# A change to a kernel

A Trainium2 kernel in Tile. Each change is traced through the code before it is run; then its result is given, and at the end why.

## The inputs

From the reference program:

~~~python
D_MODEL = 1024
BATCH = 1
SEQ = 256
DEPTH = 1
DEC_BATCH = 1
DEC_SEQ = 2048
PAST_LEN = 128
GRID_W = 64
WIN_ROWS = 8
WIN_COLS = 16
NA_HEADS = 8
NA_HEAD_DIM = D_MODEL // 16
NA_WIDTH = NA_HEADS * NA_HEAD_DIM
F_GROUPS = 8
F_GROUP_DIM = D_MODEL // 16
F_WIDTH = F_GROUPS * F_GROUP_DIM
MIX_WIDTH = NA_WIDTH + F_WIDTH
IN_WIDTH = 4 * NA_WIDTH + 2 * F_WIDTH
Q_BLOCK_COLS = 16
N_COL_BLOCKS = GRID_W // Q_BLOCK_COLS
K_SLAB_COLS = 2 * Q_BLOCK_COLS
RMS_EPS = 1e-6
NEG_INF = -1e30
kernel_name = 'hybrid_na_fourier_encoder'
_drawn_inputs = setup_inputs
def setup_inputs(seed: int = 0) -> dict:
    key = jax.random.key(seed)
    ks = jax.random.split(key, 12)
    f32 = jnp.float32
    nrm = lambda k, shp: jax.random.normal(k, shp, f32)
    return {
        'x_prompt': nrm(ks[0], (BATCH, SEQ, D_MODEL)),
        'x_sample': nrm(ks[1], (DEC_BATCH, DEC_SEQ, D_MODEL)),
        'w_in': nrm(ks[2], (DEPTH, D_MODEL, IN_WIDTH)) * D_MODEL ** -0.5,
        'rpb': nrm(ks[3], (DEPTH, NA_HEADS, 2 * WIN_ROWS - 1, 2 * WIN_COLS - 1)) * 0.5,
        'w_fourier': nrm(ks[4], (DEPTH, F_WIDTH, F_WIDTH)) * F_WIDTH ** -0.5,
        'b_fourier': nrm(ks[5], (DEPTH, F_WIDTH)) * 0.01,
        'g_pre': 1.0 + 0.1 * nrm(ks[6], (DEPTH, D_MODEL)),
        'g_na': 1.0 + 0.1 * nrm(ks[7], (DEPTH, NA_WIDTH)),
        'g_f': 1.0 + 0.1 * nrm(ks[8], (DEPTH, F_WIDTH)),
        'w_out': nrm(ks[9], (DEPTH, MIX_WIDTH, D_MODEL)) * MIX_WIDTH ** -0.5,
        'g_post': 1.0 + 0.1 * nrm(ks[10], (DEPTH, D_MODEL)),
    }
def setup_inputs(seed=0):
    import zlib
    import numpy as np
    out = dict(_drawn_inputs(seed))
    spreads = {}
    factors = {'b_fourier': 7.811}
    for name, (base, spread) in spreads.items():
        noise = np.random.default_rng([zlib.crc32(name.encode()), seed]).standard_normal(out[name].shape)
        drawn = base * np.exp(spread * noise) if base else spread * noise
        out[name] = __import__('jax').numpy.asarray(drawn.astype(out[name].dtype))
    for name, factor in factors.items():
        out[name] = (out[name] * factor).astype(out[name].dtype)
    return out
~~~

## The kernel

This version passes the check below. Parts that the changes do not touch are left out, as marked.

~~~python
from collections import deque
from contextlib import ExitStack
import numpy as np
import concourse.bacc as bacc
import concourse.bass as bass
import concourse.tile as tile
from concourse import mybir
from concourse.bass_utils import run_bass_kernel_spmd
F32 = mybir.dt.float32
F32R = mybir.dt.float32r
AF = mybir.ActivationFunctionType
ALU = mybir.AluOpType
PSUM = bass.MemoryType.PSUM
DRAM = bass.MemoryType.DRAM
TP, TS = 256, 2048
T = TP + TS
D = 1024
KC = 8
NA = 512
EPS = 1e-6
BIG = 1e30
NCOL = 1168
NG = 13
NK = 16
BP = (3, 5)
WP = (7, 9, 11)
HALF = ((0, 28), (4, 8), (12, 16), (20, 24))
KW = (24, 32, 32, 24)
KC0 = (0, 8, 24, 40)
KP0 = (0, 8, 24, 32)
ORD = ((0, 1, 2, 3, 4, 5, 6, 7, 8, 9, 10), (7, 8, 9, 10, 0, 1, 2, 3, 4, 5, 6))
YB = 2
NS = 2
PB = 2
WB = 2
SQ = 288
VB = 3
MAN = {mybir.EngineType.Activation, mybir.EngineType.DVE, mybir.EngineType.Pool, mybir.EngineType.SP}
# ... lines 39 to 156 left out
def pbc(ap, n=128):
    return bass.AP(tensor=ap.tensor, offset=ap.offset, ap=[[0, n]] + [list(d) for d in ap.ap[1:]])
def mm3(nc, out, lh, ll, rh, rl, first, last):
    nc.tensor.matmul(out, lh, rh, start=first, stop=False)
    nc.tensor.matmul(out, lh, rl, start=False, stop=False)
    nc.tensor.matmul(out, ll, rh, start=False, stop=last)
def build(tc, A, O):
# ... lines 164 to 166 left out
    cst = es.enter_context(tc.tile_pool(name="cst", bufs=1))
    dr = es.enter_context(tc.tile_pool(name="dr", bufs=1, space=DRAM))
    qD = dr.tile([4, 128, T], F32, name="qD")
    kD = dr.tile([4, 128, T], F32, name="kD")
    vD = [dr.tile([32, w, 512], F32, name="vD%d" % i) for i, w in enumerate(KW)]
    vP = dr.tile([4, 4, 32, 512], F32, name="vP")
    zD = dr.tile([2, 512, T], F32, name="zD")
    ZD = dr.tile([128, 16, 512], F32, name="ZD")
    uD = dr.tile([TP, 512], F32, name="uD")
    vN, uN = [dr.tile([2, 32, 32, 512], F32, name=n) for n in ("vN", "uN")]
    sD = dr.tile([5, 128, 4, 512], F32, name="sD")
    xD = dr.tile([7, 128, 4, 512], F32, name="xD")
    oD = dr.tile([T, D], F32, name="oD")
    yD = dr.tile([2, 4, 128, T], F32, name="yD")
    woD = dr.tile([2, 2, 4, 128, D], F32, name="woD")
    tD = dr.tile([4, 128, 2, 1520], F32, name="tD")
    ident = cst.tile([128, 128], F32, name="ident")
    ones = cst.tile([128, 1], F32, name="ones")
    nc.vector.memset(ones, 1.0)
    epst = cst.tile([128, 1], F32, name="epst")
    nc.vector.memset(epst, EPS)
    gpre = cst.tile([128, KC], F32, name="gpre")
    gmix = cst.tile([128, KC], F32, name="gmix")
    bfs = cst.tile([128, 4], F32, name="bfs")
    invt = cst.tile([128, 18], F32, name="invt")
    invf = cst.tile([128, 18], F32, name="invf")
    inva = cst.tile([128, 18], F32, name="inva")
    dnyq = cst.tile([128, 2], F32, name="dnyq")
    cm = cst.tile([128, 80], F32, name="cm")[:, :64].rearrange("p (b x) -> p b x", b=2)
    pf = ExitStack()
    gp = es.enter_context(tc.tile_pool(name="gp", bufs=NG))
    ph = ExitStack()
    hp = ph.enter_context(tc.tile_pool(name="hp", bufs=1))
    st = ph.enter_context(tc.tile_pool(name="st", bufs=2))
    ps = es.enter_context(tc.tile_pool(name="ps", bufs=3, space=PSUM))
    mmc = [0]
    def mmt(n):
        x = mmc[0] % 5 > 2
        mmc[0] += 1
        return ps.tile([128, n], F32, tag="t" if x else "a", name="mm", bufs=2 if x else 3)
    onesq = hp.tile([128, 128], F32, name="onesq")
    csm = hp.tile([128, 80], F32, name="csm")
    rmask = hp.tile([128, 16], F32, name="rmask")
    ssq = hp.tile([128, 32], F32, name="ssq")
    nc.gpsimd.memset(onesq, 1.0)
    def gt(shape, dtype, name):
        return gp.tile(shape, dtype, tag="g", name=name)
    def load(shape, src, name):
        t = gt(shape, F32, name)
        nc.sync.dma_start(t, src)
        return t
    US = [128, 2, 512]
    BS = [128, KC, 128]
    W = {"v": [], "u": []}
    wt = []
    wn = [0]
    def k8(dtype, name, shape=(128, 4, 512)):
        return hp.tile(list(shape), dtype, tag="k8", name=name, bufs=NK)
    def chunk():
        if wn[0] % 4 == 0:
            wt.append(k8(F32R, "wc"))
        wn[0] += 1
        return wt[-1][:, (wn[0] - 1) % 4]
    def split_w(m, src, ks=range(2)):
        for k in ks:
            h, l = chunk(), chunk()
            g = gpre[:, len(W[m]):len(W[m]) + 1]
            nc.scalar.activation(h, src[:, k], AF.Copy, scale=g)
            nc.vector.scalar_tensor_tensor(out=l, in0=src[:, k], scalar=g, in1=h.bitcast(F32),
                                           op0=ALU.mult, op1=ALU.subtract)
            W[m].append((h, l))
    def fold_u(raw, t):
        gj = raw.rearrange("p k (g j) -> p k g j", j=64)
        hgs = t.rearrange("p k (h g s) -> p k h g s", h=2, s=32)
        for k in range(2):
            nc.scalar.copy(hgs[:, k, :, :, 0], gj[:, k, :, ::32].rearrange("p g h -> p h g"))
        for h, op in ((0, ALU.add), (1, ALU.subtract)):
            nc.gpsimd.tensor_tensor(out=hgs[:, :, h, :, 1:], in0=gj[:, :, :, 1:32], in1=gj[:, :, :, 63:32:-1], op=op)
    PL = [(None, b) for b in range(2)] + [(s, b) for s in range(NS) for b in range(2)]
    def xsrc(c):
        return A["xt"][c] if c < 2 else A["xs"][c - 2]
    def row_tile(c):
        s, b = PL[c]
        return c if s is None else 2 + 4 * b + s
    def xload(c):
        xs[c] = load(BS, xsrc(c), "xr")
    def x_split(c, ks=slice(0, 8), cast=nc.scalar.copy):
        if c not in xh:
            xh[c] = gt(BS, F32R, "xh"), gt(BS, F32R, "xl")
        h, l = xh[c][0][:, ks], xh[c][1][:, ks]
        if cast:
            cast(h, xs[c][:, ks])
        if cast == nc.vector.tensor_copy:
            return
        nc.vector.tensor_tensor(out=l, in0=xs[c][:, ks], in1=h.bitcast(F32), op=ALU.subtract)
    def rows_load(i):
        xm[i] = k8(F32, "xm", (128, 2, D))
        nc.sync.dma_start(xm[i], A["xm"][2 * i:2 * i + 2].rearrange("t p d -> p t d"))
    def rows_square(i):
        t = xm.pop(i)
        for x in range(2):
            nc.scalar.activation(t[:, x], t[:, x], AF.Square, accum_out=ssq[:, 2 * i + x:2 * i + x + 1])
    def row_scales(c0, n):
        t, y, s = [st.tile([128, 8], F32, tag="r" + x, name="r" + x, bufs=1)[:, :n] for x in "tys"]
        p = ssq[:, c0:c0 + n]
        nc.scalar.activation(t, p, AF.Ln, scale=1.0 / D, bias=epst)
        nc.scalar.activation(y, t, AF.Exp, scale=-0.5)
        nc.vector.tensor_scalar(s, p, -0.5 / D, -0.5 * EPS, ALU.mult, ALU.add)
        nc.vector.tensor_tensor(out=t, in0=y, in1=y, op=ALU.mult)
        nc.vector.tensor_tensor(out=t, in0=t, in1=s, op=ALU.mult)
        nc.vector.scalar_tensor_tensor(out=invt[:, c0:c0 + n], in0=t, scalar=1.5, in1=y, op0=ALU.add, op1=ALU.mult)
    def spread(p, c0, n):
        for x in range(n):
            nc.tensor.matmul(p[:, 128 * x:128 * x + 128], onesq, dg[c0][:, 128 * x:128 * x + 128], start=True, stop=True)
        dg.pop(c0)
    def diag(c0, n):
        dg[c0] = et("dg")
        for x in range(n):
            nc.scalar.activation(dg[c0][:, 128 * x:128 * x + 128], ident, AF.Copy, scale=invt[:, c0 + x:c0 + x + 1])
    ivp, dg = {}, {}
    def diag_group(sg):
        for b in range(2):
            diag(2 + 8 * sg + 4 * b, 4)
    def spread_group(sg):
        ivp[sg] = [ps.tile([128, 512], F32, tag="b", name="iv", bufs=2) for b in range(2)]
        for b in range(2):
            spread(ivp[sg][b], 2 + 8 * sg + 4 * b, 4)
    def p_mm(m, c, kps):
        if (m, c) not in acc:
            acc[m, c] = ps.tile([128, 512], F32, tag="b", name="mm", bufs=2) if (m, c) == ("u", 2) else mmt(512)
        xh_, xl_ = xh[c]
        for kk in range(2 * kps[0], 2 * kps[-1] + 2):
            mm3(nc, acc[m, c], xh_[:, kk], xl_[:, kk], W[m][kk][0], W[m][kk][1], kk == 0, kk == KC - 1)
    def vu_out(m, c):
        s, b = PL[c]
        o = st.tile([128, 512], F32, tag="f", name=m + "o", bufs=3)
# ... lines 303 to 314 left out
    def put_rows(m, sg, b, s, o):
        r = 16 * sg + 4 * s
        nc.sync.dma_start((vN if m == "v" else uN)[b, r:r + 4].rearrange("r c e -> (r c) e"), o)
    VC = ((0, 0, 0, 24, 0), (1, 0, 8, 24, 0), (1, 1, 0, 8, 24), (2, 0, 24, 8, 0), (2, 1, 0, 24, 8), (3, 1, 8, 24, 0))
    def v_copy(i):
        x, b, c0, n, d0 = VC[i]
        nc.sync.dma_start(vD[x][:, d0:d0 + n], vN[b][:, c0:c0 + n])
    uu_ = {}
    def u_load(n2):
        t = uu_[n2] = hp.tile([128, 2, 512], F32R, tag="vw", name="ut", bufs=3)
        for a in range(4):
            nc.sync.dma_start(t[32 * a:32 * a + 32, 1].bitcast(F32), uN[a // 2][:, 16 * (a % 2) + n2])
    def u_split(n2):
        t = uu_[n2]
        nc.scalar.copy(t[:, 0], t[:, 1].bitcast(F32))
        nc.vector.tensor_tensor(out=t[:, 1], in0=t[:, 1].bitcast(F32), in1=t[:, 0].bitcast(F32), op=ALU.subtract)
    def u_stage1(n2):
        t = uu_.pop(n2)
        pz = ps.tile([128, 512], F32, tag="b", name="pz", bufs=2)
        mm3(nc, pz, f1h, f1l, t[:, 0], t[:, 1], True, True)
        z = st.tile([128, 512], F32, tag="f", name="z", bufs=3)
        nc.scalar.copy(z, pz)
        nc.sync.dma_start(ZD[:, n2, :], z)
    nq = {}
    bnew = {}
    f_ = lambda t: t.bitcast(F32)
    def n_load(x):
        if type(x) is tuple:
            nq[x] = k8(F32, "nx")
            nc.sync.dma_start(nq[x], A["xq"][0, x[0], x[1]])
            return
        nx = [k8(F32, "nx") for kh in range(2)]
        for kh in range(2):
            for b in range(2):
                nq[x, kh, b] = nx[kh][:, 2 * b:2 * b + 2]
                nc.sync.dma_start(nq[x, kh, b], A["xq"][1, kh, b][:, 2 * x:2 * x + 2])
    def n_scale(x, kh, b, ks=range(4)):
        v_ = nq[kh, b] if x is None else nq[x, kh, b]
        for k in ks if x is None else range(2):
            kk = 4 * kh + 2 * (x or 0) + k
            nc.vector.scalar_tensor_tensor(out=v_[:, k], in0=v_[:, k], scalar=gpre[:, kk:kk + 1],
                                           in1=ivp[int(x is not None)][b], op0=ALU.mult, op1=ALU.mult)
    def n_put(x, j, kh, b):
        nc.sync.dma_start(xD[j, :, 2 * x:2 * x + 2], nq[x, kh, b])
    def n_diff(x, q):
        n = lambda kh, b: nq[x, kh, b]
        T2 = lambda o, i, j, op: nc.gpsimd.tensor_tensor(out=o, in0=i, in1=j, op=op)
        if q == 0:
            for j, kh, b in ((6, 1, 1), (0, 0, 0), (1, 1, 0)):
                n_put(x, j, kh, b)
            return
        j, o, i0, i1, op = ((4, (1, 1), (1, 1), (0, 1), ALU.subtract), (3, (0, 1), (0, 1), (0, 0), ALU.subtract),
                            (2, (0, 0), (1, 1), (0, 0), ALU.add), (5, (1, 0), (0, 0), (1, 0), ALU.subtract))[q - 1]
        T2(n(*o), n(*i0), n(*i1), op)
        n_put(x, j, *o)
    def n_sum(x):
        if x == 0:
            nq["t3"] = k8(F32, "nt")
        o, i0, i1, op = (("t3", (1, 1), (0, 1), ALU.subtract), ((0, 1), (0, 1), (0, 0), ALU.subtract),
                         ((0, 0), "t3", (0, 0), ALU.add), ((1, 0), (0, 0), (1, 0), ALU.subtract))[x]
        nc.vector.tensor_tensor(out=nq[o], in0=nq[i0], in1=nq[i1], op=op)
    def n_first(j):
        src = nq[((0, 0), (1, 0), (0, 0), (0, 1), "t3", (1, 0), (1, 1))[j]]
        h, l = bnew[0, j] = [k8(F32R, "x" + x) for x in "hl"]
        nc.scalar.copy(h, src)
        nc.vector.tensor_tensor(out=l, in0=src, in1=f_(h), op=ALU.subtract)
    def b_get(j):
        h, l = [k8(F32R, "x" + x) for x in "hl"]
        nc.sync.dma_start(l.bitcast(F32), xD[j])
        bnew[1, j] = h, l
    def b_split(j):
        h, l = bnew[1, j]
        nc.scalar.copy(h, l.bitcast(F32))
        (nc.gpsimd if j in BP else nc.vector).tensor_tensor(out=l, in0=l.bitcast(F32), in1=h.bitcast(F32),
                                                            op=ALU.subtract)
    RV, RU = [], []
    def r_sum(q):
        x, y = divmod(q, 2)
        o, i0, i1, op = ((RV[0], RV[0], RU[0], ALU.subtract), (RU[0], RU[0], RU[1], ALU.add),
                         (RU[1], RU[1], RV[0], ALU.subtract), (RV[1], RV[1], RU[1], ALU.subtract))[x]
        ks = slice(2 * y, 2 * y + 2)
        nc.vector.tensor_tensor(out=o[:, ks], in0=i0[:, ks], in1=i1[:, ks], op=op)
    def r_put(x):
        nc.sync.dma_start(sD[x], (RU[1], RV[0], RU[0], RU[1], RV[1])[x])
    op_ = {}
    def op_load(j):
        if j < 2:
            l = [load(US, A["wv"][j][:, 2 * x:2 * x + 2], "vr") for x in range(2)]
        else:
            l = [gt(US, F32R, "vl") for x in range(2)]
            for x in range(2):
                nc.sync.dma_start(f_(l[x]), sD[(3, 2, 1, 0, 4)[j - 2]][:, 2 * x:2 * x + 2])
        op_[j] = [None, l]
    def op_split(j):
        r = op_[j][1]
        h = op_[j][0] = [gt(US, F32R, "vh"), hp.tile([128, 2, 512], F32R, tag="vw", name="vh", bufs=3)]
        l = op_[j][1] = [gt(US, F32R, "vl") for x in range(2)] if j < 2 else r
        for x in range(2):
# ... lines 413 to 417 left out
            else:
                nc.scalar.copy(h[x], src)
                nc.vector.tensor_tensor(out=l[x], in0=src, in1=f_(h[x]), op=ALU.subtract)
    def et(name):
        return st.tile([128, 512], F32, tag="e", name=name, bufs=6)
    def vu(sg, S, hooks):
        seq = [(j, s) for j in range(3) for s in S]
        for x in range(0, len(S), 2):
            seq += [(j, s) for j in (3, 4, 5) for s in S[x:x + 2]]
        seq += [(6, s) for s in S]
        loads, splits = {2: ({0: (2, 3), 3: (4,), 4: (5,), 6: (6,)}, {2: 2, 4: 3, 6: 4, 8: 5, 10: 6}),
                         4: ({0: (2,), 2: (3,), 6: (4,), 9: (5,), 14: (6,)}, {4: 2, 8: 3, 12: 4, 14: 5, 20: 6})}[len(S)]
        uc, u4 = {}, {}
        for i, (j, s) in enumerate(seq):
# ... lines 432 to 444 left out
            if j == 0:
                uc[s] = et("uc")
                nc.scalar.copy(uc[s], p)
            elif j == 2:
                T2(uc[s], uc[s])
# ... lines 450 to 452 left out
            else:
                o = st.tile([128, 512], F32, tag="f", name="vuo", bufs=3)
# ... lines 455 to 459 left out
    def pair(i):
        return i if i < 8 else 15 - i
    ASRC = ((0, 0), (0, 1), 1, 0, (1, 0), (1, 1), (0, 1))
    def w_load(i):
        wr[i] = [load(BS, A["wz"][2 * pair(i) + x], "wr") for x in range(2)]
    def w_sums(i, last=False):
        h = lambda f, k: wr[i][f][:, 4 * k:4 * k + 4]
        T2 = lambda o, i, j, op: nc.gpsimd.tensor_tensor(out=o, in0=i, in1=j, op=op)
        if last:
            T2(h(0, 1), h(0, 1), wo[i][:, 1], ALU.subtract)
            return
        wo[i] = gt([128, 2, 4, 128], F32, "ws")
        T2(wo[i][:, 0], h(1, 0), h(1, 1), ALU.add)
        T2(wo[i][:, 1], wo[i][:, 0], h(0, 0), ALU.subtract)
        T2(h(1, 0), h(0, 0), h(1, 0), ALU.subtract)
    def a_split(i, j):
# ... lines 476 to 478 left out
        if pair(i) < 6:
            nc.scalar.copy(o[:, 0], src)
            nc.vector.tensor_tensor(out=o[:, 1], in0=src, in1=o[:, 0].bitcast(F32), op=ALU.subtract)
        else:
# ... lines 483 to 489 left out
    def b_raw(b):
        wh, wl = [gt(BS, F32R, "w" + x) for x in "hl"]
        src = wp_[b]
        if b < 12:
            nc.scalar.copy(wh, src)
            (nc.gpsimd if b in WP else nc.vector).tensor_tensor(out=wl, in0=src, in1=wh.bitcast(F32), op=ALU.subtract)
        else:
            nc.scalar.activation(wh, src, AF.Copy, scale=-0.125)
            nc.vector.scalar_tensor_tensor(out=wl, in0=src, scalar=-0.125, in1=wh.bitcast(F32), op0=ALU.mult,
                                           op1=ALU.subtract)
        wb[b] = wh, wl
    mt = []
    def t_load(x):
        mt.append(k8(F32, "mt", (128, 2048)))
        nc.sync.dma_start(mt[0][:, :1520], A["tr"][x])
    def t_mask(x, q):
        t = mt[0][:, :1520].rearrange("p (i x) -> p i x", x=80)
        if q == 0:
            nc.vector.tensor_tensor(out=t, in0=csm.unsqueeze(1).to_broadcast([128, 19, 80]), in1=t, op=ALU.subtract)
        else:
            nc.gpsimd.tensor_tensor(out=t[:, 8:], in0=t[:, 8:],
                                    in1=rmask[:, :11].unsqueeze(2).to_broadcast([128, 11, 80]), op=ALU.add)
    def t_store(x):
        pr, h = divmod(x, 2)
        nc.sync.dma_start(tD[pr][:, h], mt.pop()[:, :1520])
    man = ExitStack()
    man.enter_context(tc.manual_schedule(engines=MAN))
    hot = ps.tile([128, 128], F32, tag="c", name="hot", bufs=1)
    for i in range(9):
        nc.tensor.matmul(hot, onesq, onesq, start=True, stop=True)
    warm = cst.tile([128, 1], F32, name="warm")
    f1 = st.tile([128, 128], F32, name="f1", bufs=1)
    f1h = st.tile([128, 128], F32R, name="f1h", bufs=1)
    f1l = st.tile([128, 128], F32R, name="f1l", bufs=1)
    acc, xs, xh, xm = {}, {}, {}, {}
    raw = {}
    RV.extend(k8(F32, "rv") for x in range(2))
    RU.extend(k8(F32, "ru") for x in range(2))
    part = lambda a, kp: a[:, kp % 2 * 2:kp % 2 * 2 + 2]
    def x_part(c, kp, q=nc.sync):
        if kp == 0:
            xs[c] = gt(BS, F32, "xr")
        ks = slice(2 * kp, 2 * kp + 2)
        q.dma_start(xs[c][:, ks], xsrc(c)[:, ks])
    nc.sync.dma_start(RV[0][:, 0], A["wv"][0][:, 0])
    nc.scalar.dma_start(gpre, A["gpre"])
    x_part(0, 0, nc.scalar)
    nc.scalar.preload_act_table_set("natural_log_exp_and_others")
    nc.scalar.copy(warm, ones)
    nc.sync.dma_start(RV[0][:, 1], A["wv"][0][:, 1])
    x_part(1, 0)
    x_part(2, 0)
    for kp in range(4):
        ks = slice(2 * kp, 2 * kp + 2)
        v = part(RV[kp // 2], kp)
        if kp:
            nc.sync.dma_start(v, part(A["wv"][kp // 2], kp))
            for c in range(3):
                x_part(c, kp)
        if kp == 0:
            x_split(0, ks, nc.vector.tensor_copy)
        split_w("v", v[:, 0:1], (0,))
        x_split(0, ks, None if kp == 0 else nc.scalar.copy)
        split_w("v", v[:, 1:2], (0,))
        x_split(1, ks)
        x_split(2, ks)
    for x in range(4):
        raw[x] = load(US, A["wu"][x], "wr")
    def u_prep(x):
        u = part(RU[x // 2], x)
        fold_u(raw[x], u)
        split_w("u", u)
    nc.sync.dma_start(ident, A["ident"])
    rows_load(0)
    rows_load(1)
# ... lines 565 to 567 left out
    rows_load(3)
    for kp in range(4):
        for c in range(3):
            p_mm("v", c, (kp,))
    u_prep(1)
    xload(4)
# ... lines 574 to 583 left out
    for c in range(3):
        vu_out("v", c)
    nc.scalar.copy(f1h, f1)
    nc.vector.tensor_tensor(out=f1l, in0=f1, in1=f1h.bitcast(F32), op=ALU.subtract)
    for kp in range(4):
        for c in range(3):
            p_mm("u", c, (kp,))
    for i in (3, 2, 4):
        rows_square(i)
    row_scales(4, 6)
    wp_ = []
    def wz_load(n):
        for x in range(n):
            wp_.append(load(BS, A["wz"][len(wp_)], "wr"))
    for c in range(3):
        vu_out("u", c)
    def wo_load(x):
        wor[x] = load((128, D), A["wo"][x // 4, x % 4], "wr")
    def wo_split(x):
        w = wor.pop(x)
        g = gmix[:, x:x + 1]
        o = k8(F32R, "wo", (128, 2, D))
        nc.scalar.activation(o[:, 0], w, AF.Copy, scale=g)
        nc.vector.scalar_tensor_tensor(out=o[:, 1], in0=w, scalar=g, in1=f_(o[:, 0]), op0=ALU.mult, op1=ALU.subtract)
        for y in range(2):
            nc.sync.dma_start(woD[x // 4, y, x % 4], f_(o[:, y]))
    wor = {}
    for c in range(3, 6):
# ... lines 612 to 619 left out
        if c == 4:
# ... lines 621 to 625 left out
            for k in range(KC):
                for t in range(2):
                    ts = slice(128 * t, 128 * t + 128)
                    nc.vector.scalar_tensor_tensor(out=xp[:, k, ts], in0=xs[t][:, k], scalar=gpre[:, k:k + 1],
                                                   in1=ivt[:, ts], op0=ALU.mult, op1=ALU.mult)
            nc.scalar.copy(hp_, xp)
            nc.vector.tensor_tensor(out=lp_, in0=xp, in1=f_(hp_), op=ALU.subtract)
        if c == 5:
# ... lines 634 to 639 left out
        if c == 3:
            ivt = ps.tile([128, 256], F32, tag="c", name="ivt", bufs=1)
# ... lines 642 to 644 left out
    for b in range(16):
# ... lines 646 to 669 left out
        o = st.tile([128, 256], F32, tag="f", name="f", bufs=3)
# ... lines 671 to 683 left out
    def call(f, *a):
        return lambda: f(*a)
    def t_step(x, j):
        if j == 0:
            t_load(x)
        if j in (3, 4):
            t_mask(x, j - 3)
        if j == 5:
            t_store(x)
    hooks = {}
    def at(i, f, *a):
        hooks.setdefault(i, []).append(call(f, *a))
# ... lines 696 to 705 left out
    def load_z(gq):
        r = []
        for j in range(2):
            z = gt([128, 2, 512], F32, "zg")
            for i in range(2):
                g8 = (gq * 4 + 2 * j + i) * 8
                nc.sync.dma_start(z[:, i, :], ZD[g8:g8 + 8].rearrange("o n c -> (o n) c"))
            r += [z[:, 0, :], z[:, 1, :]]
        return r
    def load_d(j):
        return load([128, 8, 128], A["d2"][:, 8 * j:8 * j + 8, :], "d2")
    zgs = []
    for i in range(16):
# ... lines 719 to 733 left out
        o = [st.tile([128, 1024], F32, tag="f", name="f", bufs=3) for x in range(2)]
        uu = {}
        def e_(name):
            uu[name] = st.tile([128, 512], F32, tag="e", name=name, bufs=6)
            return uu[name]
        def dst(f, b):
            if kind % 2 == 0:
                return o[f].rearrange("p (x b c) -> p b x c", b=2, c=32)[:, b]
            if kind == 1:
                return o[f][:, 512 * b:512 * b + 512]
            return o[f].rearrange("p (y b x c) -> p y x b c", y=2, b=2, c=16)[:, b]
        def src(a):
            if kind % 2 == 0:
                return a.rearrange("p (x c) -> p x c", c=32)
            if kind == 1:
                return a
            return a.rearrange("p (x b c) -> p x b c", b=2, c=16)
        def comb(f, b, u, p, op=ALU.add):
            nc.vector.tensor_tensor(out=dst(f, b), in0=src(uu[u]), in1=src(p), op=op)
        def store(f):
            ts = slice(TP + 1024 * sg, TP + 1024 * sg + 1024)
            if kind < 2:
                silu_[0] = nc.scalar.activation(o[f], o[f], AF.Silu)
                nc.sync.dma_start(zD[kind, (blk + f) * 128:(blk + f) * 128 + 128, ts], o[f])
            else:
                nc.sync.dma_start((kD if kind == 2 else qD)[blk + f, :, ts], o[f])
        silu_ = [None]
        for j in range(7):
# ... lines 762 to 827 left out
            if j == 0:
                nc.scalar.copy(e_("u0"), p)
            elif j == 1:
                comb(0, 0, "u0", p)
# ... lines 832 to 850 left out
    kp = es.enter_context(tc.tile_pool(name="kp", bufs=2, side="right"))
    tp = es.enter_context(tc.tile_pool(name="tp", bufs=1, side="right"))
    tp.tile([128, 72], F32, name="pad")
    jl = es.enter_context(tc.tile_pool(name="jl", bufs=3, side="right"))
    pq_ = ExitStack()
    sqp = pq_.enter_context(tc.tile_pool(name="sqp", bufs=1, side="right"))
    sqs = sqp.tile([128, T], F32, name="sqs")
    ab = pf.enter_context(tc.tile_pool(name="ab", bufs=1))
    ptb = [ps.tile([128, 512], F32, tag="t", name="ptb", bufs=2) for i in range(2)]
    for x in ptb:
        nc.vector.memset(x, 0.0)
    pg = ExitStack()
    sm = pg.enter_context(tc.tile_pool(name="smF", bufs=1))
    f256 = sm.tile([128, 2, 258], F32, name="f256")
    nc.sync.dma_start(f256, A["f256"])
    up = sm.tile([128, 2, 512], F32, name="up")
    nc.sync.dma_start(up, uD.rearrange("(t p) c -> p t c", p=128))
    zgs.append(load_z(3))
    cs2 = sm.tile([128, 2, 64], F32, name="cs2")
    nc.sync.dma_start(cs2, A["cs"])
    c32 = sm.tile([128, 4, 96], F32, name="c32")
    nc.sync.dma_start(c32, A["c32"])
    wf = sm.tile([128, 4, 512], F32, name="wf")
    nc.sync.dma_start(wf, A["wf"])
    AB = []
    for m in range(2):
        AB.append([ab.tile([128, 2, 1280], F32R, name=f"ab{x}{m}") for x in "hl"])
    a32 = ab.tile([96, NCOL], F32R, name="a32")
    AC = [[x[:, c % 2] for x in AB[c // 2]] for c in range(4)]
    def split_ps(dh, dl, src, vec=False):
        nc.vector.tensor_copy(dh, src) if vec else nc.scalar.copy(dh, src)
        nc.vector.tensor_tensor(out=dl, in0=src, in1=dh.bitcast(F32), op=ALU.subtract)
    def dft(p, c, pairs):
        sts = [(p[32 * r:32 * r + 32], slice(256, 512, 8)) for r in range(3)] if c == 4 else \
            [(p, slice(c * 128, c * 128 + 128))]
        for out, cols in sts:
            for x, (z, d) in enumerate(pairs):
                nc.tensor.matmul(out, z[:, cols], d, start=x == 0, stop=x == len(pairs) - 1)
    def split_ab(gq, c, view, p):
        if c < 4:
            split_ps(view(AC[c][0]), view(AC[c][1]), p, gq == 0 and c < 3)
        else:
            nc.scalar.copy(view(a32), p)
            lo = view(a32[64:96])
            nc.vector.tensor_tensor(out=lo, in0=p[64:96], in1=lo.bitcast(F32), op=ALU.subtract)
    def stage2(gq, zg, c):
# ... lines 897 to 899 left out
        p = ps.tile([np_, 4, 64], F32, tag="c" if x else "b", name="pab", bufs=1 if x else 2)
# ... lines 901 to 904 left out
        if gq == 0:
            p = ps.tile([np_, 1], F32, tag="a", name="pny")
            dft(p, c, [(zg[0], dnyq[:, m:m + 1])])
            split_ab(gq, c, lambda a: a[:, 1024:1025], p)
        if gq == 2:
            p = ps.tile([np_, 129], F32, tag="a", name="pup")
            dft(p, c, [(up[:, t], f256[:, t, 129 * m:129 * m + 129]) for t in range(2)])
            split_ab(gq, c, lambda a: a[:, 1025:1154], p)
    PQ = []
    w32 = ab.tile([96, 512], F32R, name="w32")
    def pq(m, c):
        if c == 0:
            PQ.append([gt([128, 2, 512], F32R, "pq" + x) for x in "hl"])
        p = ps.tile([128, 512], F32, tag="a", name="ppq")
        for x in range(2):
            nc.tensor.matmul(p[64 * x:64 * x + 64], cs2[:, m, :], wf[:, 2 * c + x, :], start=True, stop=True)
        split_ps(PQ[m][0][:, c], PQ[m][1][:, c], p)
    def pq32():
        p = ps.tile([96, 512], F32, tag="a", name="ppq")
        for c in range(4):
            nc.tensor.matmul(p, c32[:, c], wf[:, c], start=c == 0, stop=c == 3)
        nc.scalar.copy(w32, p)
        nc.vector.tensor_tensor(out=w32[32:64], in0=p[32:64], in1=w32[32:64].bitcast(F32), op=ALU.subtract)
# ... lines 928 to 934 left out
    def load_k(pr):
        k = KK[pr] = kp.tile([128, T], F32, tag="kh", name="kk")
        for x in range(2):
            ts = slice(x * (T // 2), (x + 1) * (T // 2))
            nc.sync.dma_start(k[:, ts], kD[pr, :, ts])
    KK = {}
    TB = {}
    def load_t(pr, kind):
        t = TB[pr, kind] = tp.tile([128, 2400], F32, tag="tb", name="tb", bufs=2)
        if kind == 0:
            nc.sync.dma_start(t[:, :512], A["tp"][pr])
            nc.sync.dma_start(t[:, 512:1792].rearrange("p (h x) -> p h x", h=2), tD[pr][:, :, :640])
        else:
            nc.sync.dma_start(t[:, :1760].rearrange("p (h x) -> p h x", h=2), tD[pr][:, :, 640:])
    def mask_p(pr):
        v = TB[pr, 0][:, :512].rearrange("p (b x c) -> p b x c", b=2, c=32)
        nc.gpsimd.tensor_tensor(out=v, in0=cm.unsqueeze(2).to_broadcast([128, 2, 8, 32]), in1=v, op=ALU.subtract)
    def group(pr, i):
        if i == 0:
            return dict(pr=pr, R=None, ts=slice(0, TP), nr=4, kw=(32, 32))
        R, hc = divmod(i - 1, 2)
        return dict(pr=pr, R=R, hc=hc, ts=slice(TP + 512 * R, TP + 512 * R + 512), nr=11 if R else 8,
                    kw=KW[2 * hc:2 * hc + 2])
    def halves(g):
        a, b = HALF[g["R"]]
        return [(0, 256, a)] if b == a + 4 and b % 16 else [(0, 128, a), (128, 128, b)]
    def prep(g):
        pr = g["pr"]
        ql = g["q"] = jl.tile([128, 256], F32, tag="q", name="q", bufs=4)
        if g["R"] is None:
            nc.sync.dma_start(ql, qD[pr, :, :TP])
            return
        for x, n, r in halves(g):
            t0 = TP + 1024 * (r // 16) + 512 * g["hc"]
            q = qD[pr, :, t0:t0 + 512].rearrange("p (b x) -> p b x", b=2)[:, :, 16 * (r % 16):16 * (r % 16) + n // 2]
            nc.sync.dma_start(ql.rearrange("p (b x) -> p b x", b=2)[:, :, x // 2:x // 2 + n // 2], q)
    def prep_v(g):
        cs = slice(g["pr"] * 128, g["pr"] * 128 + 128)
        v = g["v"] = jl.tile([128, 8, 128], F32, tag="v", name="v", bufs=VB)
        g["za"] = jl.tile([128, 256], F32, tag="za", name="za", bufs=VB)
        g["ch"], g["pp"] = [], []
        if g["R"] is None:
            nc.sync.dma_start(v[:, :4], vP.rearrange("k r c e -> (r c) k e")[:, :, cs])
            nc.sync.dma_start(g["za"], zD[1, cs, :TP])
            for b in range(2):
                g["ch"].append([(0, 128)])
                g["pp"].append([(0, x, 128, 2 * b + x, True, True) for x in range(2)])
            return
        r0, r1 = HALF[g["R"]]
        for b, w in enumerate(g["kw"]):
# ... lines 985 to 991 left out
            if g["R"]:
                g["ch"].append([(0, n), (n, n), (2 * n, 3 * w)])
                g["pp"].append([(1, None, n, 4 * b + 1, True, False), (2, None, 3 * w, 4 * b + 2, False, False),
                                (0, 0, n, 4 * b, False, False), (0, 1, n, 4 * b + 3, False, True)])
            else:
                g["ch"].append([(0, n), (n, n)])
                g["pp"].append([(j, x, n, 4 * b + 2 * x + j, j == 0, j == 1) for x in range(2) for j in range(2)])
        for x, n, r in halves(g):
            t0 = TP + 1024 * (r // 16) + 512 * g["hc"] + 32 * (r % 16)
            nc.sync.dma_start(g["za"][:, x:x + n], zD[1, cs, t0:t0 + n])
    def scores(g):
        nr = g["nr"]
        kk = KK[g["pr"]].rearrange("p (r c) -> p r c", c=64)
        if "w" in g:
            sp = [ps.tile([128, 352], F32, tag="c", name="s", bufs=1), *ptb,
                  ps.tile([128, 352], F32, tag="a", name="s", bufs=3)]
        else:
            sp = [ps.tile([128, 352], F32, tag="b" if x == 3 else "a", name="s", bufs=2 if x == 3 else 3)
                  for x in range(4)]
        R = g["R"]
        for b, w in enumerate(g["kw"]):
            if R is None:
                seq = [(y, 0, 4, 0, KP0[2 * b + y]) for y in range(2)]
            else:
                c0, r = KC0[2 * g["hc"] + b], 4 + HALF[R][0] - 4 * (R > 0)
                seq = [(0, r, 11, 0, c0), (1, r + 11, 4, 0, c0), (1, r + 4, 7, 4, c0)] if R else \
                    [(y, r + 24 * y, 8, 0, c0) for y in range(2)]
            for y, k, n, j, c0 in seq:
                for h in range(2):
                    hs = slice(64 * h, 64 * h + 64)
                    nc.tensor.matmul(sp[2 * b + h][64 * y:64 * y + 64, j * w:(j + n) * w],
                                     g["q"][hs, 128 * b + 64 * y:128 * b + 64 * y + 64],
                                     kk[hs, k:k + n, c0:c0 + w], start=True, stop=True)
        g["s"] = sp
        if "w" in g:
            return
        wide = [w == 32 and (g["R"] is not None or b) for b, w in enumerate(g["kw"])]
        g["w"] = [jp.tile([128, 2, 352 if x else 264], F32, tag="ww" if x else "wn", name="w", bufs=WB) for x in wide]
        g["m"] = [jp.tile([128, 8], F32, tag="m", name="m", bufs=4) for b in range(2)]
    def rows(a, w):
        return a.rearrange("p (i x) -> p i x", x=w)
    def bias_max(g, b, h):
        nr, w = g["nr"], g["kw"][b]
        n = nr * w
        if g["R"] is None:
            tv = rows(TB[g["pr"], 0][:, (2 * b + h) * n:(2 * b + h) * n + n], w)
        else:
            x0 = (g["R"] == 0) * 512 + h * nr * 80
            c0 = (0, 24, 24, 56)[2 * g["hc"] + b]
            tv = rows(TB[g["pr"], int(g["R"] > 0)][:, x0:x0 + nr * 80], 80)[:, :, c0:c0 + w]
        nc.vector.tensor_tensor_reduce(out=rows(g["w"][b][:, h, :n], w), in0=rows(g["s"][2 * b + h][:, :n], w), in1=tv,
                               scale=1.0, scalar=3.0e38, op0=ALU.add, op1=ALU.min, accum_out=g["m"][b][:, h:h + 1])
    def exps(g, b, h):
        w, m = g["w"][b][:, h, :g["nr"] * g["kw"][b]], g["m"][b]
        nc.scalar.activation(w, w, AF.Exp, bias=m[:, h:h + 1], scale=-1.0, accum_out=m[:, 2 + h:3 + h])
    def soft(g, b):
        m = g["m"][b]
        nc.vector.reciprocal(m[:, 4:6], m[:, 2:4])
        for h in range(2):
            w = g["w"][b][:, h, :g["nr"] * g["kw"][b]]
            nc.gpsimd.tensor_scalar(w, w, m[:, 4 + h:5 + h], 1.0, ALU.mult, ALU.mult)
    G = [group(pr, i) for pr in range(4) for i in range(9)]
    sc = kp.tile([128, T], F32, tag="kl", name="sc", bufs=1)
# ... lines 1055 to 1069 left out
    sm = pg.enter_context(tc.tile_pool(name="smY", bufs=2))
    sqy = pq_.enter_context(tc.tile_pool(name="sqy", bufs=1, side="right"))
    y0 = sqy.tile([128, 2, 4, 128], F32, name="y0")
    for t, (g, x) in enumerate(zip(G, (0, 512))):
# ... lines 1074 to 1078 left out
        g["m"] = [sqy.tile([128, 8], F32, name="m%d%d" % (t, b)) for b in range(2)]
    def y_mm(e, ti):
        n = 386 if ti == 2 else 384
        cs = slice(384 * ti, 384 * ti + n)
        p1 = ps.tile([128, 512], F32, tag="a", name="py1")
        p2 = ps.tile([128, 512], F32, tag="b", name="py2", bufs=2)
        es_ = slice(e * 128, e * 128 + 128)
        for m, p in ((0, p1), (1, p2)):
# ... lines 1087 to 1089 left out
            if m == (e == 0 and ti == 2):
                nc.tensor.matmul(p1[:, :n], w32[:, es_], a32[:, cs], start=False, stop=True)
        return p1, p2, n
    def y_out(e, ti, p1, p2, n, f=None):
        t1 = sm.tile([128, 386], F32, tag="t1", name="t1", bufs=3)
# ... lines 1095 to 1097 left out
        def comb(out, sl, op, view=None):
            a, b = t1[:, sl], p2[:, sl]
            if view is not None:
                a, b = view(a), view(b)
            nc.vector.tensor_tensor(out=out, in0=a, in1=b, op=op)
        nk = 4 if ti == 2 else 6
        k20 = 6 * ti
        v3 = lambda a: a.rearrange("p (k l) -> p k l", l=64)
        l0 = 1 if ti else 0
        Y3 = Y[:, TP:].rearrange("p (k l) -> p k l", l=128)
        comb(Y3[:, k20:k20 + nk, l0:64], slice(0, nk * 64), ALU.subtract, lambda a: v3(a)[:, :, l0:64])
        kend = 15 - k20 - nk
        comb(Y3[:, 15 - k20:kend if kend >= 0 else None:-1, 127:64:-1], slice(0, nk * 64), ALU.add,
             lambda a: v3(a)[:, :, 1:64])
        Yt = Y[:, TP:].rearrange("p (k l) -> p k l", l=64)
# ... lines 1113 to 1127 left out
    def first_soft(g, f=None):
        if f:
            for y in range(4):
                bias_max(g, *divmod(y, 2))
            f()
        for y in range(4):
            if f is None:
                bias_max(g, *divmod(y, 2))
            exps(g, *divmod(y, 2))
    order = ExitStack()
    for e in range(4):
        Y = sqy.tile([128, T], F32, tag="Y", name="Y", bufs=2)
        if e < 3:
# ... lines 1141 to 1150 left out
            for i in range(T // SQ if e < 2 else 1):
# ... lines 1152 to 1154 left out
                elif e == 2:
                    sq = sm.tile([128, SQ], F32, tag="sqf", name="sqf", bufs=2)
                    nc.scalar.activation(sq[:, :TP], Y[:, :TP], AF.Square)
                    nc.gpsimd.tensor_tensor(out=sqs[:, :TP], in0=sqs[:, :TP], in1=sq[:, :TP], op=ALU.add)
                else:
                    sq = sm.tile([128, SQ], F32, tag="sqf", name="sqf", bufs=2)
# ... lines 1161 to 1164 left out
        py = y_mm(e, 2)
        scores(G[0])
        first_soft(G[0], lambda: y_out(e, 2, *py))
        py = y_mm(e, 0)
# ... lines 1169 to 1171 left out
        sq = sm.tile([128, SQ], F32, tag="sqf", name="sqf", bufs=2)
        y_out(e, 0, *py, lambda: (nc.scalar.copy(y0h[0], y0[:, 0]),
                                  nc.scalar.activation(sq[:, :TP], Y[:, :TP], AF.Square)))
        nc.vector.tensor_tensor(out=y0h[1], in0=y0[:, 0], in1=y0h[0].bitcast(F32), op=ALU.subtract)
# ... lines 1176 to 1180 left out
        py = y_mm(e, 1)
# ... lines 1182 to 1188 left out
    jp = pt.enter_context(tc.tile_pool(name="jp", bufs=2))
    sm = pt.enter_context(tc.tile_pool(name="smA", bufs=2))
    ysq = sm.tile([128, T + 64], F32, name="ysq", bufs=1)
    gpb = sm.tile([128, D], F32, name="gpb", bufs=1)
    V = nc.vector
    def rsq_ops(dst, ssum, n, scale):
        l, y, s, t = [sm.tile([128, n], F32, tag="d%s%d" % (x, n), name="d" + x, bufs=1) for x in "lyst"]
        nc.scalar.activation(l, ssum, AF.Ln, scale=scale, bias=epst)
        nc.scalar.activation(y, l, AF.Exp, scale=-0.5)
        V.tensor_scalar(s, ssum, -0.5 * scale, -0.5 * EPS, ALU.mult, ALU.add)
        def second():
            V.tensor_tensor(out=t, in0=y, in1=y, op=ALU.mult)
            V.tensor_tensor(out=t, in0=t, in1=s, op=ALU.mult)
            V.scalar_tensor_tensor(out=dst, in0=t, scalar=1.5, in1=y, op0=ALU.add, op1=ALU.mult)
        later.append(second)
    later = []
    def run_later():
        while later:
            later.pop(0)()
    ftiles = [{"t": t, "half": 1} for t in range(18)]
    atiles = [{"t": t, "half": 0, "i": i} for i, t in enumerate((0, 1, 2, 3, 16, 17, *range(4, 16)))]
    def ys_load(d):
        t, half = d["t"], d["half"]
        ts = slice(t * 128, t * 128 + 128)
        d["raw"] = sm.tile([128, 4, 128], F32, tag="yr", name="yr", bufs=3)
        nc.sync.dma_start(d["raw"], yD[half, :, :, ts].rearrange("c p t -> p c t"))
        if half:
            d["z"] = sm.tile([128, 4, 128], F32, tag="yz", name="yz", bufs=1)
            nc.sync.dma_start(d["z"], zD[0, :, ts].rearrange("(c p) t -> p c t", p=128))
    def ys_mul(d):
        if d["half"]:
            nc.gpsimd.tensor_tensor(out=d["raw"], in0=d["raw"], in1=d["z"], op=ALU.mult)
    def y_parts(d):
        d["h"] = sm.tile([128, 4, 128], F32R, tag="yh", name="yh", bufs=3)
        d["l"] = sm.tile([128, 4, 128], F32R, tag="yl", name="yl")
    def y_hi(d):
        if "h" not in d:
            d["h"] = sm.tile([128, 4, 128], F32R, tag="yh", name="yh", bufs=3)
        nc.scalar.copy(d["h"], d["raw"])
    def y_lo(d):
        if "l" not in d:
            d["l"] = sm.tile([128, 4, 128], F32R, tag="yl", name="yl")
        V.tensor_tensor(out=d["l"], in0=d["raw"], in1=d["h"].bitcast(F32), op=ALU.subtract)
    def ys_split(d):
        y_hi(d)
        y_lo(d)
    def out_mm(d, n, js, p, w):
        for j in js:
            c, x = divmod(j, 3)
            nc.tensor.matmul(p, (d["l"] if x == 2 else d["h"])[:, c], w(n, int(x == 1), c), start=j == 0, stop=j == 11)
    def of_load(d):
        d["of"] = gt([128, D], F32, "of")
        nc.sync.dma_start(d["of"], oD[d["t"] * 128:d["t"] * 128 + 128, :])
    def xt_load(d):
        d["xt"] = gt([128, D], F32, "xt")
        nc.sync.dma_start(d["xt"], A["xn"][d["t"] * 128:d["t"] * 128 + 128, :])
    def f_mm(k, js=range(12)):
        d, n = ftiles[k // 2], k % 2
        if js[0] == 0:
            d["p"] = ps.tile([128, 512], F32, tag="b", name="po", bufs=2)
        out_mm(d, n, js, d["p"], lambda n, x, c: wo1[n][c][:, x])
    def a_mm(d, n, js=range(12)):
        if js[0] == 0:
            d["p"] = ps.tile([128, 512], F32, tag="a" if n else "b", name="po", bufs=3 if n else 2)
        out_mm(d, n, js, d["p"], lambda n, x, c: WO[x][:, c, n * 512:n * 512 + 512])
    def f_evac(k):
        d, n = ftiles[k // 2], k % 2
        t, p = d["t"], d.pop("p")
        if n == 0:
            d["o"] = gt([128, D], F32, "ofs")
        o = d["o"]
        ns = slice(n * 512, n * 512 + 512)
        if n:
            nc.scalar.activation(o[:, ns], p, AF.Copy, scale=invf[:, t:t + 1])
            nc.sync.dma_start(oD[t * 128:t * 128 + 128, :], o)
        else:
            V.tensor_scalar(o[:, ns], p, invf[:, t:t + 1], None, ALU.mult)
    def f_norm(ts):
        p = ps.tile([128, 18], F32, tag="c", name="pfn", bufs=1)
        for t in ts:
            nc.tensor.matmul(p[:, t:t + 1], sqs[:, t * 128:t * 128 + 128], ones, start=True, stop=True)
        ts = slice(ts[0], ts[-1] + 1)
        rsq_ops(invf[:, ts], p[:, ts], ts.stop - ts.start, 1.0 / 512)
    def a_norm(ds):
        p = ps.tile([128, 128], F32, tag="c", name="pna", bufs=1)
        for j, d in enumerate(ds):
            nc.tensor.matmul(p[:, j:j + 1], ysq[:, d["i"] * 128:d["i"] * 128 + 128], ones, start=True, stop=True)
        n = len(ds)
        rsq_ops(inva[:, ds[0]["i"]:ds[0]["i"] + n], p[:, :n], n, 1.0 / 512)
    def transp(g, b):
        ch = g["ch"][b]
        n, z = len(ch) * 128, ch[0][1]
        o = jp.tile([128, 2, 384], F32, tag="pt", name="pt", bufs=PB)
        for h in range(2):
            for j, (c0, nk) in enumerate(ch):
                nc.tensor.transpose(ptb[h][:nk, j * 128:j * 128 + 128], g["w"][b][:, h, c0:c0 + nk], ident)
            if h == 0:
                nc.scalar.copy(o[:z, h, :n], ptb[h][:z, :n])
            else:
                V.tensor_copy(o[:z, h, :n], ptb[h][:z, :n])
        g["pt"] = g.get("pt", []) + [o]
    yt = {}
    def pv(g):
        pr, R = g["pr"], g["R"]
        p = ps.tile([128, 2, 128], F32, tag="c", name="pv", bufs=1)
        for b, pp in enumerate(g["pp"]):
            for j, y, nk, v, first, last in pp:
                o = slice(0, 128) if y is None else slice(64 * y, 64 * y + 64)
                for h in range(2):
                    hs = slice(64 * h, 64 * h + 64)
                    nc.tensor.matmul(p[hs, b, o], g["v"][:nk, v, hs], g["pt"][b][:nk, h, j * 128 + o.start:j * 128 + o.stop],
                                     start=first, stop=last)
        ts = g["ts"]
        if R is None:
            hc = 0
            za = g["za"].rearrange("p (b r x c) -> p b x r c", b=2, x=2, c=16)
            view = lambda a: a.rearrange("p (r b x c) -> p b x r c", b=2, x=2, c=16)
            cut = lambda a: a.rearrange("p b (x r c) -> p b x r c", x=2, c=16)
            cuts = lambda a: [a[:, b] for b in range(2)]
        else:
            cuts = lambda a: [a]
            hc = g["hc"]
            za = g["za"].rearrange("p (r b c) -> p b r c", b=2, c=16)
            view = lambda a: a.rearrange("p (r x b c) -> p x b r c", x=2, b=2, c=16)[:, hc]
            cut = lambda a: a.rearrange("p b (r c) -> p b r c", c=16)
        p4 = cut(p)
        both = lambda f, *a: [f(*x) for x in zip(*(cuts(y) for y in a))]
        if hc == 0:
            yt[0] = jp.tile([128, 512], F32, tag="y", name="y", bufs=YB)
        y = yt[0][:, :ts.stop - ts.start]
        both(lambda o, i, z: V.tensor_tensor(out=o, in0=i, in1=z, op=ALU.mult), view(y), p4, za)
        if pr == 0:
            both(lambda o, i: nc.scalar.activation(o, i, AF.Square), view(ysq[:, ts]), p4)
        else:
            sq = jp.tile([128, 256], F32, tag="sqa", name="sqa", bufs=2)
            s4 = cut(sq.rearrange("p (b x) -> p b x", b=2))
            nc.scalar.activation(sq, p.rearrange("p b x -> p (b x)"), AF.Square)
            both(lambda o, i: nc.gpsimd.tensor_tensor(out=o, in0=o, in1=i, op=ALU.add), view(ysq[:, ts]), s4)
        if R is None or hc:
            if R == 0:
                for x, r in enumerate(HALF[0]):
                    nc.sync.dma_start(yD[0, pr, :, TP + 64 * r:TP + 64 * r + 256], y[:, 256 * x:256 * x + 256])
            else:
                t0 = 0 if R is None else TP + 64 * HALF[R][0]
                nc.sync.dma_start(yD[0, pr, :, t0:t0 + y.shape[1]], y)
    WO = []
    NT = {4: range(2, 4), 8: range(4, 8), 10: range(8, 13), 12: range(13, 18)}
    YSQ = {2: [(Y2, 256, 512), (Y2, 512, 1024)], 3: [(Y, 256, 512), (Y2, 1024, 1664)], 4: [(Y2, 1664, 2304)],
# ... lines 1337 to 1356 left out
    for k in range(2, len(G) + 1):
        pr, i = divmod(k, 9)
        g, f = G[k] if k < len(G) else None, G[k - 1] if k else None
        if pr < 3:
            if i == 3:
# ... lines 1362 to 1368 left out
        if k == 23:
            wp = pt.enter_context(tc.tile_pool(name="wp", bufs=1, side="right"))
            WO.extend(wp.tile([128, 4, D], F32R, name="w0%d" % x) for x in range(2))
# ... lines 1372 to 1426 left out
        if k == 12:
            pq_.close()
        if k + 1 < len(G):
            prep_v(G[k + 1])
        if k + 3 < len(G):
            prep(G[k + 3])
        if k == 28:
            xk = [kp.tile([128, T], F32, tag=x, name="xk", bufs=n) for x, n in (("kh", 2), ("kl", 1))]
# ... lines 1435 to 1445 left out
    def evac(d, p, ns, q):
        of, sa = d["of"], d["sa"]
        V.scalar_tensor_tensor(out=of[:, ns], in0=p, scalar=inva[:, d["i"]:d["i"] + 1], in1=of[:, ns],
                               op0=ALU.mult, op1=ALU.add)
        jk = sm.tile([128, 512], F32, tag="jk", name="jk", bufs=1)
        nc.scalar.activation(jk[:, :ns.stop - ns.start], of[:, ns], AF.Square, accum_out=sa[:, q:q + 1])
    def a_evac(d, n):
        if n == 0:
            d["sa"] = sm.tile([128, 6], F32, tag="sa", name="sa")
        evac(d, d.pop("p"), slice(n * 512, n * 512 + 512), n)
    def part_sum(sa):
        V.tensor_scalar(sa[:, 2:3], sa[:, 0:1], 1.0 / D, EPS, ALU.mult, ALU.add)
        V.tensor_scalar(sa[:, 4:5], sa[:, 2:3], -0.5, None, ALU.mult)
    def guess(d, q=1):
        sa = d["sa"]
        r = d["r"] = sm.tile([128, 4], F32, tag="sr", name="sr")
        nc.scalar.activation(r[:, 3:4], sa[:, q:q + 1], AF.Ln, scale=1.0 / D, bias=sa[:, 2:3])
        nc.scalar.activation(r[:, 1:2], r[:, 3:4], AF.Exp, scale=-0.5)
    def factor(d, q=1):
        sa, r = d["sa"], d["r"]
        s, y, x = r[:, 0:1], r[:, 1:2], r[:, 2:3]
        V.tensor_scalar(s, sa[:, q:q + 1], -0.5 / D, sa[:, 4:5], ALU.mult, ALU.add)
        V.tensor_scalar(x, y, s, y, ALU.mult, ALU.mult)
        V.tensor_scalar(s, x, 1.5, y, ALU.add, ALU.mult)
    def residual(d, n):
        of, xt, s = d["of"], d["xt"], d["r"][:, 0:1]
        ns = slice(n * 512, n * 512 + 512)
        if "og" in d:
            V.scalar_tensor_tensor(out=xt[:, ns], in0=d["og"][:, ns], scalar=s, in1=xt[:, ns], op0=ALU.mult,
                                   op1=ALU.add)
        else:
            V.scalar_tensor_tensor(out=of[:, ns], in0=ptb[n], scalar=s, in1=of[:, ns], op0=ALU.mult, op1=ALU.mult)
            nc.gpsimd.tensor_tensor(out=xt[:, ns], in0=of[:, ns], in1=xt[:, ns], op=ALU.add)
        nc.sync.dma_start(O["yo"][d["t"] * 128:d["t"] * 128 + 128, ns], xt[:, ns])
    def last_tile(d, b):
        og = d["og"] = gt([128, D], F32, "og")
        nc.gpsimd.tensor_tensor(out=og[:, :512], in0=d["of"][:, :512], in1=gpb[:, :512], op=ALU.mult)
        for q, ns in enumerate((slice(512, 896), slice(896, 1024))):
            p = ps.tile([128, 384], F32, tag="a", name="pl", bufs=3)[:, :ns.stop - ns.start]
            for j in range(12):
                c, x = divmod(j, 3)
                nc.tensor.matmul(p, (d["l"] if x == 2 else d["h"])[:, c], WO[x == 1][:, c, ns], start=j == 0,
                                 stop=j == 11)
            if q == 0:
# ... lines 1490 to 1496 left out
        guess(d, 3)
        V.tensor_tensor(out=og[:, 512:], in0=ptb[1], in1=d["of"][:, 512:], op=ALU.mult)
        factor(d, 3)
        for n in range(2):
            residual(d, n)
    for j, d in enumerate(atiles):
# ... lines 1503 to 1517 left out
        if j == 0:
            for n in range(2):
                nc.scalar.copy(ptb[n], gpb[:, n * 512:n * 512 + 512])
        if j == 17:
            last_tile(d, atiles[16])
# ... lines 1523 to 1536 left out
def kernel(**inputs):
    arrays = {**layout({k: np.asarray(v) for k, v in inputs.items()}), **constants()}
    nc = bacc.Bacc("TRN2", target_bir_lowering=False, num_devices=1, dynamic_dma_scratch_size=1024)
    A = {k: nc.dram_tensor(k, v.shape, mybir.dt.from_np(v.dtype), kind="ExternalInput").ap()
         for k, v in arrays.items()}
    O = {"yo": nc.dram_tensor("yo", (T, D), F32, kind="ExternalOutput").ap()}
    with tile.TileContext(nc) as tc:
        build(tc, A, O)
    r = run_bass_kernel_spmd(nc, [arrays], core_ids=[0])
    y = np.asarray(r.results[0]["yo"])
    return y[:TP].reshape(1, TP, D), y[TP:].reshape(1, TS, D)
~~~

## The check

Each version is built for the chip and then run in the instruction-level simulator with its race detector on. The run must end, and the outputs must be finite and agree with the reference within bounds. A version can fail by a data race, a semaphore race, a deadlock, NaN or inf, wrong values, a read of memory that it has not written, or a refusal by the build. The simulator fills memory that was never written with NaN and refuses most reads of bytes that still belong to an earlier tile. Tile gives a tile its slot at its first write; tiles of one tag take their slots in the order in which the code first writes them, while other ready work may be reordered; a deadlock over slots is found when the kernel is built. The race detector takes semaphore waits and drains, with what follows from them, as order. Queue order serves between TensorE's matmuls and transposes, except in the row-tile case below; on another engine it does not order a compute instruction's write after an earlier compute instruction's read, whatever the distance. It also counts as data races, when nothing orders them, two engines on one PSUM bank and 32-partition quadrant, reads included; two matmuls from different row tiles of one tiling mode into one bank and quadrant; and two Pool instructions in which different Q7 cores both read or both write the same 16 partitions, the cores being counted from each operand's start partition. A wait on an engine's compute instruction covers its earlier compute instructions. Most reads of SBUF or PSUM bytes last written under another tensor's name are refused, padding included.

## Change 1, to the kernel above

~~~diff
--- before.py
+++ after.py
@@ -526,14 +526,14 @@
     RV.extend(k8(F32, "rv") for x in range(2))
     RU.extend(k8(F32, "ru") for x in range(2))
     part = lambda a, kp: a[:, kp % 2 * 2:kp % 2 * 2 + 2]
-    def x_part(c, kp, q=nc.sync):
+    def x_part(c, kp):
         if kp == 0:
             xs[c] = gt(BS, F32, "xr")
         ks = slice(2 * kp, 2 * kp + 2)
-        q.dma_start(xs[c][:, ks], xsrc(c)[:, ks])
+        nc.sync.dma_start(xs[c][:, ks], xsrc(c)[:, ks])
     nc.sync.dma_start(RV[0][:, 0], A["wv"][0][:, 0])
     nc.scalar.dma_start(gpre, A["gpre"])
-    x_part(0, 0, nc.scalar)
+    x_part(0, 0)
     nc.scalar.preload_act_table_set("natural_log_exp_and_others")
     nc.scalar.copy(warm, ones)
     nc.sync.dma_start(RV[0][:, 1], A["wv"][0][:, 1])
@@ -1281,7 +1281,10 @@
         o = jp.tile([128, 2, 384], F32, tag="pt", name="pt", bufs=PB)
         for h in range(2):
             for j, (c0, nk) in enumerate(ch):
-                nc.tensor.transpose(ptb[h][:nk, j * 128:j * 128 + 128], g["w"][b][:, h, c0:c0 + nk], ident)
+                for y in range(2):
+                    ys = slice(64 * y, 64 * y + 64)
+                    nc.tensor.transpose(ptb[h][:nk, j * 128 + 64 * y:j * 128 + 64 * y + 64], g["w"][b][ys, h, c0:c0 + nk],
+                                        ident[ys, ys])
             if h == 0:
                 nc.scalar.copy(o[:z, h, :n], ptb[h][:z, :n])
             else:
~~~

### Trace

1. The diff, hunk by hunk.
- Hunk 1: `x_part` loses `q`. The load of `xs[0][:, 0:2]` (pool `gp`, tag "g") moves from `nc.scalar` to `nc.sync`. Shapes and indices are unchanged.
- Hunk 2: in `transp`, each transpose of `g["w"][b][:, h, c0:c0 + nk]` becomes two, y = 0 and 1. They read partitions `ys` of `w` and `ident[ys, ys]`, and write 64 columns of `ptb[h]` (PSUM, tag "t", [128, 512] F32, 2048 bytes per partition, one bank).

2. Hunk 1, legality. The source is `A["xt"][0][:, 0:2]` and the destination `gt(BS, F32, "xr")`. It is a plain copy, with no transpose and no accumulate, and the SP queue already carries `x_part(1, 0)` and `x_part(2, 0)` of the same form. SP and ACT are both hardware-descriptor queues, so the operand is legal.

3. Hunk 1, order. The SP queue now issues `RV[0][:, 0]`, `xs[0][:, 0:2]`, `RV[0][:, 1]`, `xs[1]`, `xs[2]`. Does the reader lose its wait? The first reader is `x_split(0, ks, nc.vector.tensor_copy)`, and Tile derives its wait from the write to `xs[0]`, whichever queue issues it. Can the slot block? `xs[0]` is the first "g" tile written among the printed lines, out of NG = 13 slots, and the code order xs[0], xs[1], xs[2] is kept. ACT keeps the `gpre` load ahead of the table preload. Neither a cycle nor an unordered read follows.

4. Hunk 2, values. First trip: G[0], `R is None`, `ch = [(0, 128)]`, j = 0, nk = 128.
- y = 0: in `w[0:64, h, 0:128]`, out `ptb[h][:128, 0:64]`, identity `ident[0:64, 0:64]`.
- y = 1: in `w[64:128, h, 0:128]`, out `ptb[h][:128, 64:128]`, identity `ident[64:128, 64:128]`.
A diagonal block of the identity is a 64×64 identity. Row q of `w` lands in column j*128 + q as before, so the result equals the single transpose.

5. Middle and last trips. With R = 0, `ch = [(0, n), (n, n)]` gives columns 0 to 255. With R > 0, as in the last group G[35] (i = 8, R = 3, hc = 1, kw = (32, 24)), j = 2 has nk = 3*w = 96 or 72 and writes columns 256:320 and 320:384, inside 512. The line that sets n in `prep_v` is left out; the hunk does not alter it. The copy `o[:z, h, :n]` reads columns 0 to len(ch)*128, and the halves together write the same bytes as before. Partitions nk to z of chunk 2 keep earlier contents of `ptb`, first written by `nc.vector.memset(x, 0.0)`. No new unwritten byte is read.

6. Operand legality. `w[ys]` and `ident[ys, ys]` start at the same partition, 0 or 64, and the output starts at PSUM partition 0. The Trainium skill, "TensorE: Matmul & The Clock Gate", says that a transpose is a matmul in transpose mode, and that the row tile position follows the start partition of the two SBUF operands, at 0, 32, 64 or 96. Both halves satisfy this: the contraction is 64 partitions, at row position 0 for y = 0 and 64 for y = 1. The printed lines give no ground for a refusal.

7. Written bits. Does y = 1 damage y = 0? A first-flagged write clears bits, not data, and the column ranges are disjoint, each written once per call. Nothing in `ptb[h]` accumulates during `transp`, so the data of y = 0 stays.

8. Bank collision. Do two row tiles write one bank and quadrant? By step 6, y = 0 and y = 1 are different row tiles with the same 64-row size and the same output partitions `:nk`. Both write `ptb[h]`, one bank. On the first trip nk = 128 covers quadrants 0 to 3 for both. They are adjacent on the TensorE queue, with no instruction between them. The Trainium skill, "PSUM — Partial Sum Buffer", states that different row tiles may not reach one bank together, that software must synchronise them, and that disjoint columns of a bank and quadrant still collide. Tile gives two TensorE instructions on one tile only queue order, and the check does not accept queue order across row tiles. The column ranges 0:64 and 64:128 share no byte, and no data dependency produces a wait. The y = 1 transpose may wait on the producer of `w`, which is on another engine and says nothing about completion of y = 0.

9. Contrast with existing row tiles. In `scores`, `hs = slice(64 * h, 64 * h + 64)` selects the row tile and the output is `sp[2 * b + h]`, a separate tile per h. In `pv`, the operands `[:nk]` start at partition 0 and h only moves the output partitions. The new code has no such separation: y picks columns of one tile.

10. Remaining neighbours. The copies from `ptb[0]` (ScalarE) and `ptb[1]` (VectorE) touch different banks and wait on the last transpose into their tile, which covers the earlier ones. Space and tags do not grow.

11. Weighing. Hunk 1 is harmless, and hunk 2 is right in values and coverage. The fault is the pair of transposes at row positions 0 and 64 into the bank of `ptb[0]`, unordered on every schedule from the first `transp` call. A build refusal of the 64-row transpose is a remote alternative. The forecast is a data race, reported as a PSUM bank conflict between row tiles.

Verdict before the run: it fails with a data race (chance of passing: 6 in 100).

### Result

The version failed with a data race.

~~~text
PsumBankConflict: PSUM bank conflict (core 0): PE WRITE(ptb_4839) and the earlier PE WRITE(ptb_4839) both use PSUM bank 4, partitions 0-31, and nothing orders them: the earlier instruction is PE instruction #2925 and engine PE is only synchronized with PE instructions through #2895. PSUM collision: two Tensor Engine matmuls from different row tiles (stationary operands at SBUF partitions 0 and 64, tiling mode 64x128) write the same PSUM bank quadrant (partitions 0-127 and 0-127) without ordering. The PE array runs different row tiles of one tiling mode concurrently; on trn2 this is NRT error 1004 (PSUM_COLLISION) at 4 or more fp32 columns per matmul and silently wrong sums at 1-2 columns.
Prior Instruction I-5582 :  PE Matmult wait:S[Pool_49]>=106 out=[dt.float32@ptb_4839_set:[[512, 128], [1, 64]]] in=[dt.float32@ident_80_set:[[128, 64], [1, 64]], dt.float32@sc_5123_set:[[2304, 64], [1, 128]]] start_tensor_calc=True stop_tensor_calc=True is_transpose=True tile_size=(64, 128) tile_position=(0, 0) 
Current Instruction I-5583 :  PE Matmult out=[dt.float32@ptb_4839_set+64:[[512, 128], [1, 64]]] in=[dt.float32@ident_80_set+8256:[[128, 64], [1, 64]], dt.float32@sc_5123_set+147456:[[2304, 64], [1, 128]]] start_tensor_calc=True stop_tensor_calc=True is_transpose=True tile_size=(64, 128) tile_position=(64, 0)  update:S[PE_49]+=14
~~~

## Trying a fix

Step 8 found this fault: I-5582 at `tile_position=(0, 0)` and I-5583 at `(64, 0)` both write PSUM bank 4 through `ptb_4839`, 64 columns apart, with PE synchronized only through #2895. A repair must give each `y` its own bank; picking `ptb` by `y` instead of `h` needs no new PSUM.

~~~diff
--- before.py
+++ after.py
@@ -1280,14 +1280,16 @@
         n, z = len(ch) * 128, ch[0][1]
         o = jp.tile([128, 2, 384], F32, tag="pt", name="pt", bufs=PB)
-        for h in range(2):
-            for j, (c0, nk) in enumerate(ch):
-                for y in range(2):
-                    ys = slice(64 * y, 64 * y + 64)
-                    nc.tensor.transpose(ptb[h][:nk, j * 128 + 64 * y:j * 128 + 64 * y + 64], g["w"][b][ys, h, c0:c0 + nk],
-                                        ident[ys, ys])
-            if h == 0:
-                nc.scalar.copy(o[:z, h, :n], ptb[h][:z, :n])
+        for y in range(2):
+            ys = slice(64 * y, 64 * y + 64)
+            for h in range(2):
+                for j, (c0, nk) in enumerate(ch):
+                    x = h * (n // 2) + 64 * j
+                    nc.tensor.transpose(ptb[y][:nk, x:x + 64], g["w"][b][ys, h, c0:c0 + nk], ident[ys, ys])
+            dst = o[:z, :, :n].rearrange("p h (j y q) -> p h j y q", y=2, q=64)[:, :, :, y]
+            src = ptb[y][:z, :n].rearrange("p (h j q) -> p h j q", h=2, q=64)
+            if y == 0:
+                nc.scalar.copy(dst, src)
             else:
-                V.tensor_copy(o[:z, h, :n], ptb[h][:z, :n])
+                V.tensor_copy(dst, src)
         g["pt"] = g.get("pt", []) + [o]
     yt = {}
~~~

Within a call, row position 0 writes only `ptb[0]` and position 64 only `ptb[1]`; the next call waits on the copies out. Each bank uses at most 384 columns, all covered by the memset, and `o` keeps its layout. The new risk is the strided destination: ScalarE and VectorE fill interleaved 64-column blocks of `o`, which may at worst add a wait between them. A refusal of the view or a hidden second fault remains possible, but less likely. Chance of passing: 85 in 100.

The patched version passed the check.

The pass confirms in the simulator that, with one bank per row position, the two halves need no order between them; the patched version was not run on a chip. A bank for each `y` was not the only possible repair, as the try had it: a wait between the halves would also have served. The patch cures the fault and keeps both 64-row halves and the `nc.sync` load. It gives up the split of the copies by head: each copy now fills interleaved 64-column blocks of `o` for both heads. Hunk 1 was never run alone, so it is not proven by itself.

## Why change 1 failed

The deciding rule comes from the check and the message: queue order does not serve between two row tiles of one tiling mode that write one PSUM bank and quadrant. The Trainium skill, "PSUM — Partial Sum Buffer", agrees that software must synchronize them. Before the change each transpose read its operands from partition 0 over all 128 partitions, so all stood at one row position and queue order sufficed.

A chip would be harmed (not run): the message and the skill page give error 1004 from 4 fp32 columns per matmul, and these write 64.

The trace in hindsight. Step 8 decided it, and it holds. The runs settle the doubt of steps 6 and 11 about a refusal, since the build accepted the 64-row transpose. Hunk 1 stands in the patched version, which supports steps 2 and 3 in the simulator, though it was not tested alone. Step 5 rested on the left-out line that sets n in `prep_v` and said so. Step 3's claim about the first "g" tile was limited to printed lines.

To carry over. When a matmul or TensorE transpose is split along the partitions of its SBUF operands, check that halves of one tiling mode with different start partitions write different PSUM banks or different 32-partition quadrants, or that a wait or an explicit drain orders them. Disjoint columns of one PSUM tile are not enough.
